# A change to a kernel

A Trainium2 kernel in raw Bass. Each change is traced through the code before it is run; then its result is given, and at the end why.

## The inputs

From the reference program:

~~~python
D_MODEL = 1024
BATCH = 1
SEQ = 256
DEPTH = 2
N_META = 16
N_A_LAYERS = DEPTH // 2
N_B_LAYERS = DEPTH - N_A_LAYERS
POOL_WINDOWS = (2, 4, 8, 16)
POOL_GROUP = D_MODEL // len(POOL_WINDOWS)
SB_HEADS = 16
SB_HEAD_DIM = D_MODEL // SB_HEADS
Q_BLOCK = 128
PEER_HEADS = 8
PEER_N_KEYS = 128
PEER_N_EXPERTS = PEER_N_KEYS * PEER_N_KEYS
PEER_TOPK = 16
PEER_QUERY_DIM = 256
PEER_HALF = PEER_QUERY_DIM // 2
PEER_CHUNK = 16
EPS = 1e-6
DEPTH_2 = 1
MEM_LEN = 256
MOBA_HEADS = 8
MOBA_HEAD_DIM = 64
MOBA_BLOCK = 256
MOBA_TOPK = 3
MOBA_Q_CHUNK = 32
RET_HEADS = 4
RET_QK_DIM = 128
RET_V_DIM = 128
RET_CHUNK = 128
ROPE_BASE = 10000.0
MEM_HEADS = 4
MEM_HEAD_DIM = 128
REL_BUCKETS = 32
REL_MAX_DIST = 2048
D_FF = 2816
CONV_WIDTH = 3
NEG_INF = -1e30
MOBA_W = MOBA_HEADS * MOBA_HEAD_DIM
RET_QK_W = RET_HEADS * RET_QK_DIM
RET_V_W = RET_HEADS * RET_V_DIM
MEM_W = MEM_HEADS * MEM_HEAD_DIM
IN_SPLIT_AT = tuple(int(s) for s in np.cumsum(IN_SIZES)[:-1])
D_IN = int(sum(IN_SIZES))
def setup_inputs(seed=0):
    out = dict(first_inputs(seed))
    for name, value in second_inputs(seed + 1).items():
        if name != "x":
            out[name + "_2"] = value
    return out
def setup_inputs(seed=0):
    import zlib
    import numpy as np
    out = dict(_drawn_inputs(seed))
    spreads = {}
    factors = {'kv_norm': 2.816,
     'k_norm': 5.648,
     'q_norm': 5.212,
     'g_mix_2': 4.879,
     'ret_gn_gain_2': 8.0,
     'g_mem_2': 8.0,
     'g_ffn_2': 14.77,
     'conv_b_2': 15.024,
     'g_final_2': 8.096,
     'rel_bias_2': 3.389}
    for name, (base, spread) in spreads.items():
        noise = np.random.default_rng([zlib.crc32(name.encode()), seed]).standard_normal(out[name].shape)
        drawn = base * np.exp(spread * noise) if base else spread * noise
        out[name] = jnp.asarray(drawn.astype(out[name].dtype))
    for name, factor in factors.items():
        out[name] = (out[name] * factor).astype(out[name].dtype)
    return out
~~~

## The kernel

This version passes the check below. Parts that the changes do not touch are left out, as marked.

~~~python
from contextlib import ExitStack
import numpy as np
import concourse.bass as bass
from concourse import mybir
D = 1024
SEQ = 256
META = 16
LTOK = SEQ + META
DC = D // 128
EPS = 1e-6
NEG = -1e30
EXPERTS = 128 * 128
# ... lines 13 to 16 left out
RET_DK = 128
# ... lines 18 to 68 left out
for _name, _n in [("mix0", 8), ("mix1", 8), ("kvn", 8), ("gmix", 8), ("gmem", 8), ("gffn", 8),
                  ("knorm", 1), ("qnorm", 1), ("convb", 44), ("convw", 132)]:
    COL[_name] = _at
    _at += _n
NCOL = _at
CST = {}
_at = 0
for _name, _n in [("ident", 128), ("tri", 128), ("ones", 128), ("iota", 16), ("sel", 16), ("valid", 384)]:
    CST[_name] = _at
    _at += _n
# ... lines 79 to 85 stand in the diff
NCS2 = _at
def program(nc, xin, metain, units, cols, cst, cs2, poolm, bc_rows, peer_u, peer_v, mem, rel, out):
    fp32 = mybir.dt.float32
    bf16 = mybir.dt.bfloat16
# ... lines 90 to 96 left out
    with ctx:
# ... lines 98 to 100 left out
        def S(name):
            if name not in sems:
                sems[name] = ctx.enter_context(nc.semaphore(name))
            return sems[name]
# ... lines 105 to 124 left out
        with ExitStack() as shared:
            r0 = shared.enter_context(nc.sbuf_tensor("ring_r", [128, R * 1024], fp32r))
            r1 = shared.enter_context(nc.sbuf_tensor("a1_r", [128, A1W], fp32r))
            r2 = shared.enter_context(nc.sbuf_tensor("a2_r", [128, A2W], fp32r))
            r3 = shared.enter_context(nc.sbuf_tensor("late_r", [128, 4096], fp32r))
        wring = sb("wring", [128, R, 1024])
        a1 = sb("a1", [128, A1W])
# ... lines 132 to 134 left out
        late = sb("late", [128, 4096])
        free2 = [0]
        def take2(n, at=None):
# ... lines 138 to 152 left out
        SMALL = free2[0]
# ... lines 154 to 196 left out
        keys0 = late[:, 0:2048]
        kept = late[:, :].rearrange("p (n d) -> p n d", d=1024)
        early = sb("early", [128, 896])
        tsb = sb("tsb", [128, 32])
        bcG = late[:, 2688:3200]
        oh2 = late[:, 3200:3712]
        def cs2_(name, a=0, n=128):
            at = CS2[name] + a
# ... lines 205 to 215 stand in the diff
        free2[0] = SMALL
        xH, xL = [r2[:, o:o + 2048].rearrange("p (c t) -> p c t", t=SEQ) for o in (SMALL, SMALL + 2048)]
        take2(4096)
        w_hi = [r2[:, SMALL + 4096 + i * 1024:SMALL + 5120 + i * 1024] for i in range(WH)]
# ... lines 220 to 222 left out
        pw = take2(2048).rearrange("p (b n) -> p b n", b=2)
        spare = take2(1024)
        mrg = [a2[:, 0:1024], spare]
        memx = pw
        up_cv = a2[:, pw_at:pw_at + 1024].rearrange("p (b k t) -> p b k t", b=2, k=2)
        aT = a2[:, pw_at + 1024:pw_at + 1536].rearrange("p (b t) -> p b t", b=2)
        kmT = h[:, 2, :].rearrange("p (j t) -> p j t", t=SEQ)
        vmem = hn[:, 2, :].rearrange("p (t d) -> p t d", t=2)
        keys1 = [h[:, 2, :], hn[:, 2, :]]
        xflat = xT[:, :, :].rearrange("p c t -> p (c t)")
        zs = [[xflat[:, 0:1024], xflat[:, 1024:2048]], [a1[:, 4096 - 1024:4096], a1[:, 11264:12288]],
              [hn[:, 0, :], hn[:, 1, :]]]
        bcL = bcF[:, :]
        ps = ctx.enter_context(nc.psum_tensor("ps", [128, 8, 512], fp32))
# ... lines 237 to 285 left out
        IN_T = [8, 9, 10, 11, 12, 13, 14, 15, 0, 1, 2, 3, 4, 5, 6, 7, 16, 17, 18, 19]
# ... lines 287 to 295 left out
            return 16 + SLOTS <= n < 16 + 3 * SLOTS and (n - 16) % SLOTS < ACT_FROM and (n - 16) % SLOTS % 3 == 0
        pe_slots, dve_slots, act_slots = [0], [0], [0]
        for n in range(16 + 4 * SLOTS):
            pe_slots.append(pe_slots[-1] + (not on_dve(n)))
# ... lines 300 to 305 stand in the diff
            return slice(a * 512, (a + 1) * 512)
        block = ctx.enter_context(nc.Block())
        @block.sync
        def _(sp):
            for t, (c0, P) in enumerate(TILES[:2]):
                sp.dma_start(h[:, t, :], xin[c0:c0 + P, :]).then_inc(S("ld_h"), 16)
            sp.dma_start(h[0:META, 2, :], metain).then_inc(S("ld_h"), 16)
            sp.dma_start(poolP.rearrange("p g s t -> p (g s t)"), poolm).then_inc(S("ld_p"), 16)
            sp.dma_start(cstc[:, :], cst).then_inc(S("ld_c"), 16)
            sp.dma_start(colc[:, :], cols).then_inc(S("ld_c"), 16)
            for n in range(N_RING):
                if n == 2:
                    sp.dma_start(bcP, bc_rows[2:3, :].to_broadcast([128, D])).then_inc(S("ld_s"), 16)
                    sp.dma_start(bcF[:, :], bc_rows[0:1, :].to_broadcast([128, D])).then_inc(S("ld_f"), 16)
                    for m in range(2):
                        sp.dma_start(keys0[:, m * 1024:(m + 1) * 1024], units[KEYS0 + m, :, :]).then_inc(S("ld_k"), 16)
                if n == U0["wqA"]:
                    sp.dma_start(early[:, 0:128], cs2[:, CS2["flip"]:CS2["flip"] + 128]).then_inc(S("ld_e"), 16)
                    sp.dma_start(early[:, 128:896], cs2[:, CS2["bucket"]:NCS2]).then_inc(S("ld_e"), 16)
# ... lines 325 to 331 stand in the diff
                    sp.dma_start(bcL, bc_rows[4:5, :].to_broadcast([128, D])).then_inc(S("ld_s"), 16)
                if n == U0["oA"]:
                    sp.wait_ge(S("turned"), AT["kvA"][3] + 2)
                    for m in range(2):
                        sp.dma_start(keys1[m], units[KEYS1 + m, :, :]).then_inc(S("ld_k"), 16)
                if n == U0["mem_k"]:
                    sp.wait_ge(S("eidx"), tk_number(1, 1, 4))
                    sp.dma_start(memx[:, :, :], mem.rearrange("(t p) d -> p t d", p=128)).then_inc(S("ld_mem"), 16)
                if n in early_at:
                    sp.dma_start(early_at[n], units[in_dram[n], :, :]).then_inc(loaded(n)[0], 16)
                    continue
                if n in KEPT:
                    if n < U0["wqB"]:
                        sp.wait_ge(S("sc0_pe"), PEER_H + 1)
                        sp.dma_start(weights(n)[:, 0, :], units[in_dram[n], :, :]).then_inc(S("kept"), 16)
                    continue
                i = ring_no[n]
                if i >= R:
                    sp.wait_ge(S("w_used"), ring_units[i - R] + 1)
                sp.dma_start(wring[:, i % R, :], units[in_dram[n], :, :]).then_inc(S(f"w{i % R}"), 16)
            for t in range(2):
                for a in range(2):
                    sp.wait_ge(S("fin"), 2 * t + a + 1)
                    sp.dma_start(out[t * 128:(t + 1) * 128, half(a)], hn[:, t, half(a)]).then_inc(S("stored"), 16)
            sp.wait_ge(S("stored"), 64)
# ... lines 357 to 401 left out
        def _(pe):
            owed = {}
            def claim(*banks):
                for b in banks:
                    if b in owed:
                        pe.wait_ge(*owed.pop(b))
            def owe(sem, val, *banks):
                for b in banks:
                    owed[b] = (S(sem), val)
# ... lines 411 to 474 left out
            pe.wait_ge(S("pw"), 2)
# ... lines 476 to 604 left out
            def front(i, bg):
# ... lines 606 to 666 left out
                tokens_out(lambda c, c0, P: xTq[:, c, :], [i], DC, "q_raw", first=i,
                           between=lambda c: at("q", c, DC, "qe"))
# ... lines 669 to 681 left out
                tokens_out(lambda c, c0, P: oT[:, c, 0:P], [i], DC, "wo_h", first=i,
                           between=lambda c: at("o", c, DC, "oe"))
# ... lines 684 to 691 left out
            def stick(i, tick):
# ... lines 693 to 705 left out
                def after(p):
                    n = 8 * i + p
                    sp_ = t_of(p, nk * 256).rearrange("p (r k n) -> p r k n", r=2, k=nk)
                    pe.wait_ge(S("sp"), n + 1)
# ... lines 710 to 718 left out
                def values(p):
                    n = 8 * i + p
                    w_ = z_of(p, nk * 256).rearrange("p (r k n) -> p r k n", r=2, k=nk)
# ... lines 722 to 754 left out
            def by_parts(dst, x, w, start, stop):
                for m, (a, b) in enumerate([(x[0], w[0]), (x[0], w[1]), (x[1], w[0])]):
                    last = nc.tensor.matmul(dst, a, b, start=start and m == 0, stop=stop and m == 2)
                return last
            def split_cols_unit(b, xs, second=None):
                wh, wl = split_unit()
                claim(b)
                for c in range(DC):
                    if c == 4 and second:
                        pe.wait_ge(S("x_low"), second)
                    e = slice(c * 128, (c + 1) * 128)
# ... lines 766 to 779 stand in the diff
                if c == 0:
                    claim(b0, b0 + 1, b0 + 2, b0 + 3)
                wh, wl = split_unit()
                for t in range(2):
                    for j in range(2):
                        e = slice(j * 512, (j + 1) * 512)
                        last = by_parts(ps[:, b0 + 2 * t + j, :], [x[:, t * 128:(t + 1) * 128] for x in lhs(c)],
# ... lines 787 to 790 left out
            def split_tokens_apart(lhs, cs, chunks, b0, ready=None):
                parts = []
                if cs[0] == 0:
                    claim(b0, b0 + 1, b0 + 2, b0 + 3)
                for t in range(2):
                    if ready:
                        pe.wait_ge(S("x_low"), ready + t)
                    for i, c in enumerate(cs):
# ... lines 799 to 801 left out
                        for j in range(2):
                            e = slice(j * 512, (j + 1) * 512)
                            last = by_parts(ps[:, b0 + 2 * t + j, :], [x[:, t * 128:(t + 1) * 128] for x in lhs(c)],
# ... lines 805 to 809 left out
            def turn(src, t, b0, chunks, sem):
# ... lines 811 to 847 left out
                last = nc.tensor.matmul(ps[:, j, :], cs2_("flip"),
                                        pw.rearrange("p b n -> p (b n)")[:, j * 512:(j + 1) * 512],
                                        start=True, stop=True)
# ... lines 851 to 856 left out
            def ahead(i, t):
                n, u, b0 = SPLIT0 + i, i % 4, (0, 4)[i // 4]
# ... lines 859 to 863 left out
                if u == 0:
                    claim(b0 + t)
                for c in range(2):
                    e = slice(c * 512, (c + 1) * 512)
                    last = by_parts(ps[:, b0 + t, :], [x[:, 2 * u + c, t * 128:t * 128 + 128] for x in (xH, xL)],
# ... lines 869 to 877 left out
            for i in range(AHEAD):
                if i == 2:
                    pe.wait_ge(S("x_low"), X_PARTS["n2B"] + 2)
# ... lines 881 to 899 stand in the diff
                claim(b)
                nc.tensor.matmul(ps[:, b, 0:256], qkT[:, 12 + hd, 0:128], qkT[:, 8 + hd, :], start=True, stop=True)
                nc.tensor.matmul(ps[:, b, 256:384], qkT[:, 12 + hd, 128:256], qkT[:, 8 + hd, 128:256],
                                 start=True, stop=True).then_inc(S("rs_pe"), 1)
                owe("rs_sb", hd + 1, b)
            def ret_values():
                pe.wait_ge(S("vr_ev"), 2)
                pe.wait_ge(S("rs_sb"), 4)
                claim(6, 7)
                for hd in range(4):
                    e = slice(hd * 128, hd * 128 + 128)
                    sT = mrg[hd // 2][:, (hd % 2) * 384:(hd % 2) * 384 + 384]
                    nc.tensor.matmul(ps[:, 6, e], sT[:, 0:128], vtok[:, 1, 0, e], start=True, stop=True)
                    nc.tensor.matmul(ps[:, 7, e], sT[:, 128:256], vtok[:, 1, 0, e], start=True, stop=False)
                    nc.tensor.matmul(ps[:, 7, e], sT[:, 256:384], vtok[:, 1, 1, e], start=False, stop=True)\
                        .then_inc(S("ry_pe"), 1)
                owe("ry_ps", 1, 6, 7)
            def soft_s(n):
                b = n % 2
                claim(b)
                if n < 8:
                    c, r = n // 2, slice(64 * (n % 2), 64 * (n % 2) + 64)
                    nc.tensor.matmul(ps[:, b, 0:128], qkT[r, c, 0:128], qkT[r, 4 + c, 0:128], start=True, stop=True)
                    nc.tensor.matmul(ps[:, b, 128:384], qkT[r, c, 128:256], qkT[r, 4 + c, :], start=True, stop=True)\
                        .then_inc(S("ss_pe"), 1)
                else:
                    for t in range(2):
                        last = nc.tensor.matmul(ps[:, b, t * 256:(t + 1) * 256],
                                                qkT[:, 16 + n - 8, t * 128:(t + 1) * 128], kmT[:, n - 8, :],
                                                start=True, stop=True)
# ... lines 930 to 936 stand in the diff
                if n < 8:
                    order = [(0, 0), (1, 128), (2, 256)]
                else:
                    order = [(0, 0), (2, 128), (1, 256), (3, 384)]
                for src, dst in order:
                    last = nc.tensor.transpose(ps[:, b, dst:dst + 128], p_[:, src * 128:(src + 1) * 128], ident)
# ... lines 943 to 973 stand in the diff
                    ret_values()
                if j == 18:
                    soft_s(0)
            for n in range(12):
# ... lines 978 to 990 stand in the diff
            soft_o(11)
            for k, after in enumerate([("y_low", 8), ("yr_low", 2), ("y_low", 12)]):
                pe.wait_ge(S(after[0]), after[1])
# ... lines 994 to 1003 left out
            merged = lambda c: (xH[:, c, :], xL[:, c, :])
# ... lines 1005 to 1015 left out
            for j in range(2 * FFC):
                split_cols_unit(j % 6, (xH, xL), X_PARTS["n3"] + 4 if j == 0 else None)
# ... lines 1018 to 1025 left out
        def _(act):
# ... lines 1027 to 1038 left out
            def t_out(tag, tiles, dst, scale=1.0, tb=6):
                for n, t in enumerate(tiles):
                    c0, P = TILES[t]
                    act.wait_ge(S("turned"), AT[tag][3] + n + 1)
                    nc.scalar.activation(dst(c0, P), ps2(tb).rearrange("p (c n) -> p c n", n=128)[:, :, 0:P],
                                         ACT.Copy, scale=scale).then_inc(S("turned_out"), 1)
            def tokens_ev(units_done, tiles, dst, sem, func=ACT.Copy, b0=0):
                act.wait_ge(S("w_used"), units_done)
                for n, t in enumerate(tiles):
                    nc.scalar.activation(dst(t), ps2(b0 + 2 * n, TILES[t][1]), func).then_inc(S(sem), 1)
# ... lines 1049 to 1063 left out
            def coef(t, k, n):
                c, p = slice(k % 8, k % 8 + 1), pe_slots[n]
                act.wait_ge(S("gelu"), n + 1)
                nc.scalar.activation(cga[:, c], gel[:, c], ACT.Copy, scale=gates[t][:, k:k + 1]).then_inc(S("cga"), 1)
# ... lines 1068 to 1071 left out
                nc.scalar.activation(diag[:, p % ND, 0:W], unit_mat, ACT.Copy, scale=cga[:, c]).then_inc(S("diag_a"), 1)
# ... lines 1073 to 1081 left out
            def x_row(t):
                nc.scalar.activation(ps2(4), hT(t), ACT.Copy).then_inc(S("x_row"), 1)
            def y_out(t, m):
                act.wait_ge(S("y_pe"), m)
                nc.scalar.activation(hh(t), ps2(META_BANK if t == 2 else 6, TILES[t][1]), ACT.Copy).then_inc(S("y"), 1)
# ... lines 1087 to 1100 left out
            def scores_out(hd, tiles):
                e = slice(256 * hd, 256 * hd + 256)
                for t in tiles:
                    if t == 2:
                        nc.scalar.activation(s_meta[0:META, e], ps[0:META, 3, 0:256], ACT.Copy).then_inc(S("scM"), 1)
# ... lines 1106 to 1156 left out
            def front(i, bg):
# ... lines 1158 to 1163 left out
                def rstd_64(sums, ln, n, done):
                    act.preload_act_table_set("natural_log_exp_and_others")
                    nc.scalar.activation(sums, sums, ACT.Ln, bias=eps[:, :], scale=1.0 / 64).then_inc(S(ln), 1)
                    act.wait_ge(S(ln), n)
                    nc.scalar.activation(sums, sums, ACT.Exp, scale=-0.5).then_inc(S(done), 1)
# ... lines 1169 to 1194 left out
                for n, t in enumerate(kvt):
                    P, k0 = TILES[t][1], (256 if t == 2 else 128 * t)
                    act.wait_ge(S("kt_pe"), 2 * i + n + 1)
                    nc.scalar.activation(kT[:, :, k0:k0 + P], ps2((2, 0)[n]).rearrange("p (c n) -> p c n", n=128)[:, :, 0:P],
                                         ACT.Copy, scale=gcol("knorm")).then_inc(S("k_norm"), 1)
# ... lines 1200 to 1210 left out
                def query_raw(b):
                    act.wait_ge(S("w_used"), U0["wq" + X] + 4 * b + 4)
                    nc.scalar.activation(s_sb1[:, 512 * b:512 * b + 512], ps[:, b, :], ACT.Copy).then_inc(S("q1_raw"), 1)
# ... lines 1214 to 1235 left out
            def stick(i, tick):
# ... lines 1237 to 1244 left out
                def weights(p):
                    n = 8 * i + p
                    w_ = z_of(p, nk * 256)
                    act.wait_ge(S("dd"), n + 1)
                    nc.scalar.activation(w_, w_, ACT.Exp).then_inc(S("w"), 1)
                def out_(p):
                    n = 8 * i + p
                    act.wait_ge(S("o_pe"), n + 1)
                    nc.scalar.activation(oT[:, p, :], ps[:, 3, 384:512], ACT.Copy).then_inc(S("o_ev"), 1)
# ... lines 1254 to 1271 left out
            def w_high(n):
                if SPLIT0 <= n < N_RING:
# ... lines 1274 to 1276 left out
                    nc.scalar.activation(high(n), weights(n)[:, 0, :], ACT.Copy).then_inc(S("w_high"), 1)
            def x_high(tag, t, c0=0, c1=DC, done=1):
                act.wait_ge(S("turned_out"), AT[tag][3] + done)
                nc.scalar.activation(xH[:, c0:c1, t * 128:(t + 1) * 128],
                                     xT[:, c0:c1, t * 128:(t + 1) * 128], ACT.Copy).then_inc(S("x_high"), 1)
# ... lines 1282 to 1295 left out
            for j in range(4):
                bg.to(SIDE["mem_k"] + 3 * (j + 1))
                act.wait_ge(S("w_used"), U0["mem_k"] + j + 1)
                nc.scalar.activation(kmT[:, j, :], ps[:, j % 2, 0:256], ACT.Copy).then_inc(S("km_ev"), 1)
            bg.to(SIDE["trev"])
            act.wait_ge(S("w_used"), U0["mem_v"] + 4)
            for t in range(2):
                nc.scalar.activation(vmem[:, t, :], ps[:, 2 + t, :], ACT.Copy).then_inc(S("vm_ev"), 1)
            bg.to(SIDE["n2"])
            act.wait_ge(S("trev_sb"), 1)
            act.dma_start(trev_d, pw[0:8, 0, 0:384]).then_inc(S("trev_d"), 16)
# ... lines 1307 to 1314 left out
            bg.to(SIDE["flip"] + 3)
            act.wait_ge(S("flip_pe"), 1)
            nc.scalar.activation(biasT.rearrange("p h y -> p (h y)"), ps[:, 0:4, :].rearrange("p b n -> p (b n)"),
                                 ACT.Copy).then_inc(S("bias"), 1)
# ... lines 1319 to 1330 left out
            def in_v(k, name, b0, sem, func=ACT.Copy):
                act.wait_ge(S("w_used"), U0[name] + 4)
                for t in range(2):
                    nc.scalar.activation(vtok[:, k, t, :], ps[:, b0 + t, :], func).then_inc(S(sem), 1)
# ... lines 1335 to 1340 left out
                w_high(SPLIT0 + i)
            in_v(0, "va", 6, "va_ev")
            n0 = U0["qr"]
# ... lines 1344 to 1350 stand in the diff
                act.wait_ge(S("nmx"), n + 1)
                if n >= 2:
                    act.wait_ge(S("pt_pe"), n - 1)
                if n < 8:
                    spans, src, scale = [(0, 128), (128, 384)], p_, 1.0
                else:
                    spans, src, scale = [(0, 256), (256, 512)], ps[:, n % 2, :], RET_DK ** -0.5
                for t, (a, b) in enumerate(spans):
                    col = 8 * (n % 2) + t
# ... lines 1360 to 1371 stand in the diff
                    c, r = n // 2, slice(64 * (n % 2), 64 * (n % 2) + 64)
                    dst = yH[r, 0, c, :]
# ... lines 1374 to 1380 stand in the diff
                w_high(n0 + 2 * n + 2)
                if n == 0:
                    act.wait_ge(S("var_ready"), AT["ry"][1] + 1)
                    nc.scalar.activation(tsb[:, 16:24], tsb[:, 16:24], ACT.Ln).then_inc(S("k_ln"), 1)
                    act.wait_ge(S("k_ln"), 3)
                    nc.scalar.activation(tsb[:, 16:24], tsb[:, 16:24], ACT.Exp, scale=-0.5).then_inc(S("std_ready"), 1)
# ... lines 1387 to 1390 left out
                if n:
                    soft_oev(n - 1)
                if n in YR_AT:
# ... lines 1394 to 1406 stand in the diff
            for k in range(3):
                for c in range(4):
                    w_high(n0 + 4 * k + c + 2)
                    if c < 2:
                        act.wait_ge(S("z_ev"), 4 * k + 4)
                        nc.scalar.activation(zs[k][c], zs[k][c], ACT.Sigmoid).then_inc(S("z_sig"), 1)
            for t in range(2):
                act.wait_ge(S("mg_pe"), t + 1)
                nc.scalar.activation(xH[:, :, t * 128:(t + 1) * 128],
                                     ps2(4 + 2 * t).rearrange("p (c n) -> p c n", n=128), ACT.Copy)\
# ... lines 1417 to 1422 left out
            for t in range(2):
                for a in range(2):
                    act.wait_ge(S("out_h"), 2 * t + a + 1)
                    square_half(h[:, t, half(a)], t, a, 17 + t)
# ... lines 1427 to 1433 left out
            def a_high(j):
                act.wait_ge(S("a_T"), j + 1)
                nc.scalar.activation(aH[:, j, :], aT[:, j % 2, :], ACT.Copy).then_inc(S("a_high"), 1)
            n0 = U0["up"]
            for j in range(FFC):
                for k in range(2):
# ... lines 1440 to 1444 left out
                    nc.scalar.activation(up_cv[:, j % 2, k, :], ps[:, (2 * j + k) % 6, 0:256], ACT.Identity,
                                         scale=gcol("convw", 88 + m), bias=gcol("convb", m)).then_inc(S("cv0"), 1)
# ... lines 1447 to 1460 left out
        def _(dve):
# ... lines 1462 to 1471 left out
            def rstd(tag, src, dst, n_wait, width):
                if n_wait:
                    dve.wait_ge(S("squared"), AT[tag][0] + n_wait)
                v.tensor_scalar(dst, src, 1.0 / width, EPS, ALU.mult, ALU.add).then_inc(S("var_ready"), 1)
# ... lines 1476 to 1509 left out
            for u in range(2):
                dve.wait_ge(*loaded(u))
                w4 = weights(u)[:, 0, :].rearrange("p (g c d) -> p g c d", g=2, c=2)
                v.tensor_tensor(w4, w4, bcP[:, 512 * u:512 * u + 512].rearrange("p (g d) -> p g d", g=2)
                                .unsqueeze(2).to_broadcast([128, 2, 2, 256]), ALU.mult).then_inc(S("pw"), 1)
# ... lines 1515 to 1740 left out
            def stick(i, tick):
# ... lines 1742 to 1754 left out
                def softplus(p):
# ... lines 1756 to 1758 left out
                    v.scalar_tensor_tensor(t_, z_, 0.0, t_, ALU.max, ALU.add).then_inc(S("sp"), 1)
# ... lines 1760 to 1783 left out
            def w_low(n):
                if SPLIT0 <= n < N_RING:
                    dve.wait_ge(S("w_high"), n - SPLIT0 + 1)
                    v.tensor_tensor(low(n), weights(n)[:, 0, :], high(n), ALU.subtract).then_inc(S("w_low"), 1)
            def x_low(t):
                e = slice(t * 128, (t + 1) * 128)
                dve.wait_ge(S("x_high"), 1)
                v.tensor_tensor(xL[:, :, e], xT[:, :, e], xH[:, :, e], ALU.subtract).then_inc(S("x_low"), 1)
# ... lines 1792 to 1819 left out
            def scaled_halves(t, col):
                for a in range(2):
                    v.tensor_scalar(hn[:, t, half(a)], h[:, t, half(a)], rs[:, col:col + 1], None, ALU.mult)\
# ... lines 1823 to 1828 left out
            def x_low_half(tag, t, a, done):
                e = slice(t * 128, (t + 1) * 128)
                dve.wait_ge(S("x_high"), X_PARTS[tag] + done)
                v.tensor_tensor(xL[:, 4 * a:4 * a + 4, e], xT[:, 4 * a:4 * a + 4, e], xH[:, 4 * a:4 * a + 4, e],
                                ALU.subtract).then_inc(S("x_low"), 1)
            dve.wait_ge(S("vsum"), pe_slots[16 + 4 * SLOTS])
            v.tensor_copy(h[:, 1, half(1)], ps[:, 7, :]).then_inc(S("y"), 1)
            dve.wait_ge(S("squared"), AT["n2B"][0] + 1)
            v.tensor_copy(h[:, 1, half(0)], ps[:, 6, :]).then_inc(S("y"), 1)
# ... lines 1838 to 1845 left out
            def c2(name, a=0, n=256):
                return cs2_(name, a, n)
            def rotate(j):
# ... lines 1849 to 1856 stand in the diff
                dve.wait_ge(S("rs_pe"), hd + 1)
                v.tensor_tensor(mrg[hd // 2][:, (hd % 2) * 384:(hd % 2) * 384 + 384], ps[:, 4 + hd % 2, 0:384],
                                c2("decay", 384 * hd, 384), ALU.mult).then_inc(S("rs_sb"), 1)
            y3 = hn[:, 0, :].rearrange("p (g e) -> p g e", e=128)
# ... lines 1861 to 1866 left out
            for t in range(2):
                dve.wait_ge(S("sg"), t + 1)
                v.tensor_tensor(vtok[:, 2, t, :], ps[:, 4 + t, :], vtok[:, 2, t, :], ALU.mult).then_inc(S("gr_ev"), 1)
# ... lines 1870 to 1875 stand in the diff
                    rotate(j - 3)
                if 12 <= j < 16:
                    decayed(j - 12)
# ... lines 1879 to 1886 left out
            def soft_l(n):
                p_ = pw[:, n % 2, :]
# ... lines 1889 to 1906 left out
            def soft_n(n):
                p_ = pw[:, n % 2, :]
# ... lines 1909 to 1919 left out
            def soft_y(n):
                dve.wait_ge(S("y_high"), n + 1)
                if n < 8:
                    c, r = n // 2, slice(64 * (n % 2), 64 * (n % 2) + 64)
                    hi, lo = yH[r, 0, c, :], yL[r, c, :]
# ... lines 1925 to 1931 stand in the diff
            link(v.tensor_reduce(var, q3, AX, ALU.add))
            v.tensor_scalar(var, var, 1.0 / 128, EPS, ALU.mult, ALU.add).then_inc(S("var_ready"), 1)
            for n in range(12):
                w_low(n0 + 2 * n + 2)
                soft_n(n)
                if n - 1 in YR_AT:
# ... lines 1938 to 1944 stand in the diff
                w_low(n0 + 2 * n + 3)
                if n:
                    soft_y(n - 1)
# ... lines 1948 to 1952 left out
                if n == 2:
                    dve.wait_ge(S("gr_ev"), 2)
                    for t in range(2):
                        v.tensor_tensor(y4[:, t, :], y4[:, t, :], vtok[:, 2, t, :], ALU.mult).then_inc(S("x_ready"), 1)
            soft_y(11)
            n0 = U0["br"]
            for k in range(3):
                for c in range(4 if k < 2 else 2):
                    w_low(n0 + 4 * k + c + 2)
                for t in range(2):
# ... lines 1963 to 1971 left out
                    if k == 0:
                        v.tensor_tensor(mrg[t], P2, zs[k][t], ALU.mult).then_inc(S("br0_ps"), 1)
                    else:
                        v.tensor_tensor(zs[k][t], P2, zs[k][t], ALU.mult).then_inc(S(f"br{k}_ps"), 1)
# ... lines 1976 to 1983 left out
            for t in range(2):
                e = slice(t * 128, (t + 1) * 128)
                dve.wait_ge(S("x_high"), X_PARTS["mg"] + 1 + t)
                v.tensor_tensor(xL[:, :, e], ps2(4 + 2 * t).rearrange("p (c n) -> p c n", n=128), xH[:, :, e],
                                ALU.subtract).then_inc(S("x_low"), 1)
# ... lines 1989 to 1992 left out
            def add_t(n, sem, t, units_done, b0):
# ... lines 1994 to 2058 left out
def _n(w):
# ... lines 2060 to 2062 left out
def _pack_units(a):
# ... lines 2064 to 2066 left out
    up = np.stack([_t(w_up[:, :DFF]), _t(w_up[:, DFF:])], axis=1).reshape(-1, 128, 1024)
    keys = [a["peer_keys"][l].reshape(2, 8, 128, 128).transpose(0, 3, 1, 2).reshape(2, 128, 1024) for l in range(2)]
    kv, wq = a["w_kv"], a["peer_wq"]
    front = [_n(kv[:, :D]), _n(kv[:, D:]), _n(a["w_q"][0]), _n(a["w_o"][0]), _t(wq[1]), keys[1]]
    parts = [
        a["pool_w"][0].reshape(2, 2, 2, 128, 256).transpose(0, 3, 1, 2, 4).reshape(2, 128, 1024),
# ... lines 2073 to 2076 left out
        _n(a["w_br_attn_2"][0]), _n(a["w_br_ret_2"][0]), _n(a["w_br_mem_2"][0]), _n(a["w_out_2"][0]), up,
        _n(a["w_down_2"][0])]
    return np.ascontiguousarray(np.concatenate(parts, axis=0))
def _cols(v):
    return v.reshape(-1, 128).T
def _pack_cols(a):
    two = lambda g: np.concatenate([g, g]).reshape(128, 1)
    cw = a["conv_w_2"][0]
    return np.ascontiguousarray(np.concatenate(
        [_cols(a["norm_mix"][0]), _cols(a["norm_mix"][1]), _cols(a["kv_norm"]), _cols(a["g_mix_2"][0]),
         _cols(a["g_mem_2"][0]), _cols(a["g_ffn_2"][0]), two(a["k_norm"]), two(a["q_norm"][0]),
         _cols(a["conv_b_2"][0]), _cols(cw[0]), _cols(cw[1]), _cols(cw[2])], axis=1))
def _constants():
    f = np.float32
    i = np.arange(128)
    valid = np.zeros((128, 384), f)
    future = np.where(i[:, None] < i[None, :], 0.0, NEG)
    valid[:, 128:256] = future
    valid[META:, 256:384] = NEG
    c1 = [np.eye(128), (i[:, None] >= i[None, :]), np.ones((128, 128)), np.tile(np.arange(16), (128, 1)),
# ... lines 2097 to 2103 stand in the diff
    sin = np.concatenate([-np.sin(ang), np.sin(ang)]).astype(f)
    scale = f(RET_DK ** -0.5)
    decay = np.zeros((128, 4, 384))
    for hd in range(4):
        lg = np.log1p(-2.0 ** (-5.0 - hd))
        for a, (j0, i0, n) in {0: (0, 0, 256), 256: (128, 128, 128)}.items():
            diff = (i0 + np.arange(n))[None, :] - (j0 + i)[:, None]
            decay[:, hd, a:a + n] = np.where(diff >= 0, np.exp(lg * np.maximum(diff, 0)), 0.0)
    dist = 255 - np.arange(384)
    d = np.maximum(dist, 1).astype(f)
    large = 16 + (np.log(d / f(16)) / f(np.log(2048 / 16)) * f(16)).astype(np.int32)
    bucket = np.where(dist < 16, np.maximum(dist, 0), np.minimum(large, 31))
    hot = np.zeros((128, 384))
    hot[bucket, np.arange(384)] = 1.0
# ... lines 2118 to 2124 stand in the diff
        for t in range(LTOK):
            lo = max(0, t - w + 1)
            pool[g, lo:t + 1, t] = 1.0 / min(t + 1, w)
            pool[g, t, t] -= 1.0
    pool = pool[:, order][:, :, order]
    poolm = np.zeros((128, 4, 3, LTOK), f)
    for s, (c0, P) in enumerate(TILES):
        poolm[0:P, :, s, :] = pool[:, c0:c0 + P, :].transpose(1, 0, 2)
    return cst, cs2, poolm.reshape(128, -1)
def kernel(**inputs):
    import concourse.bacc as bacc
    from concourse.bass_utils import run_bass_kernel_spmd
    a = {k: np.asarray(v) for k, v in inputs.items()}
    cst, cs2, poolm = _constants()
    bc = np.zeros((5, D), np.float32)
    bc[0], bc[1], bc[2] = a["norm_ffn"][0], a["norm_ffn"][1], a["pool_scale"][0]
    bc[3, 0:512], bc[4] = a["ret_gn_gain_2"][0], a["g_final_2"]
    arrays = {
        "xin": a["x"][0], "metain": a["meta_tokens"], "units": _pack_units(a), "cols": _pack_cols(a),
        "cst": cst, "cs2": cs2, "poolm": poolm, "bc_rows": bc,
        "peer_u": a["peer_u"].reshape(2 * EXPERTS, D), "peer_v": a["peer_v"].reshape(2 * EXPERTS, D),
        "mem": a["mem_2"][0], "rel": a["rel_bias_2"]}
    arrays = {k: np.ascontiguousarray(v) for k, v in arrays.items()}
# ... lines 2148 to 2150 left out
    args.append(nc.dram_tensor("result", (SEQ, D), mybir.dt.float32, kind="ExternalOutput").ap())
# ... lines 2152 to 2154 left out
~~~

## The check

Each version is built for the chip and then run in the instruction-level simulator with its race detector on. The run must end, and the outputs must be finite and agree with the reference within bounds. A version can fail by a data race, a semaphore race, a deadlock, NaN or inf, wrong values, a read of memory that it has not written, or a refusal by the build. The simulator fills memory that was never written with NaN and refuses most reads of bytes that still belong to an earlier tile.

## Change 1, to the kernel above

~~~diff
--- before.py
+++ after.py
@@ -79,7 +79,7 @@
 NCST = _at
 CS2 = {}
 _at = 0
-for _name, _n in [("swap", 128), ("flip", 128), ("cosq", 256), ("sinq", 256), ("cosk", 256), ("sink", 256),
+for _name, _n in [("flip", 128), ("cosq", 256), ("sinq", 256), ("cosk", 256), ("sink", 256),
                   ("decay", 4 * 384), ("bucket", 384), ("future", 384)]:
     CS2[_name] = _at
     _at += _n
@@ -205,11 +205,11 @@
             if name in ("flip", "bucket", "future"):
                 at -= CS2["flip"] if name == "flip" else CS2["bucket"] - 128
                 return early[:, at:at + n]
-            at -= 0 if name == "swap" else 128
             return late[:, at:at + n]
         qkT = a1[:, 0:5120].rearrange("p (j t) -> p j t", t=SEQ)
         yL = r1[:, 0:5120].rearrange("p (j t) -> p j t", t=SEQ)
         vtok = a1[:, 5120:8192].rearrange("p (k t d) -> p k t d", k=3, t=2)
+        turned_sides = a1[:, 12288:13312].rearrange("p (n t) -> p n t", t=SEQ)
         yH = r1[:, 8192:11264].rearrange("p (k c t) -> p k c t", k=3, c=4)
         aH, aL = [r1[:, o:o + FFC * SEQ].rearrange("p (j t) -> p j t", t=SEQ) for o in (0, FFC * SEQ)]
         WH = 3
@@ -300,6 +300,8 @@
             dve_slots.append(dve_slots[-1] + on_dve(n))
             act_slots.append(act_slots[-1] + on_act(n))
         META_BANK = 2
+        Z_BANKS = [(3, 5), (6, 7)]
+        YR_BANKS = (6, 7)
         X_PARTS = {"n2A": 0, "n2B": 1, "mg": 3, "n3": 5}
         COL2 = {14: 21, 17: 22, 18: 23, 19: 24, 20: 25}
         def half(a):
@@ -325,7 +327,6 @@
                     sp.dma_start(tsb[0:32, 0:8], rel).then_inc(S("ld_e"), 16)
                 if n == SPLIT0 + R + AHEAD:
                     sp.wait_ge(S("w_used"), SPLIT0 + AHEAD)
-                    sp.dma_start(late[:, 0:128], cs2[:, 0:128]).then_inc(S("ld_m"), 16)
                     sp.dma_start(late[:, 128:2688], cs2[:, CS2["cosq"]:CS2["bucket"]]).then_inc(S("ld_m"), 16)
                     sp.dma_start(bcG, bc_rows[3:4, 0:512].to_broadcast([128, 512])).then_inc(S("ld_m"), 16)
                 if n == U0["in_z"]:
@@ -766,14 +767,16 @@
                     last = by_parts(ps[:, b, 0:SEQ], (wh[:, e], wl[:, e]), [x[:, c, :] for x in xs],
                                     c == 0, c == DC - 1)
                 used(last)
-            def split_halves_unit(u, b0):
+            def split_halves_unit(u, banks, between=None):
                 if u == 0:
-                    claim(b0, b0 + 1)
+                    claim(*banks)
                 wh, wl = split_unit()
                 for c in range(2):
                     e = slice(c * 512, (c + 1) * 512)
+                    if c and between:
+                        between()
                     for t in range(2):
-                        last = by_parts(ps[:, b0 + t, :], [x[:, 2 * u + c, t * 128:t * 128 + 128] for x in (xH, xL)],
+                        last = by_parts(ps[:, banks[t], :], [x[:, 2 * u + c, t * 128:t * 128 + 128] for x in (xH, xL)],
                                         (wh[:, e], wl[:, e]), u + c == 0, u + c == 4)
                 used(last)
             def split_tokens_unit(lhs, c, chunks, b0):
@@ -881,19 +884,11 @@
                 used(ahead(i, 1))
             owe("vr_ev", 2, 0, 1)
             for u in range(2, 4):
-                split_halves_unit(u, 4)
+                split_halves_unit(u, (4, 5))
             owe("gr_ev", 2, 4, 5)
             for u in range(4):
-                split_halves_unit(u, 6)
+                split_halves_unit(u, (6, 7))
             owe("va_ev", 2, 6, 7)
-            def swap(j):
-                b = 4 + j % 2
-                pe.wait_ge(S("iT_ev"), j + 1)
-                pe.wait_ge(S("ld_m"), 48)
-                claim(b)
-                nc.tensor.matmul(ps[:, b, 0:256], cs2_("swap"), qkT[:, 8 + j, :], start=True, stop=True)\
-                    .then_inc(S("sw_pe"), 1)
-                owe("rot_ps", j + 1, b)
             def ret_scores(hd):
                 b = 4 + hd % 2
                 pe.wait_ge(S("rot"), 4 + hd + 1)
@@ -930,7 +925,7 @@
                     last.then_inc(S("ss_pe"), 1)
                 owe("ss_ps", n + 1, b)
             def soft_t(n):
-                b = 2 + n % 2
+                b = 2
                 p_ = pw[:, n % 2, :]
                 pe.wait_ge(S("pn"), n + 1)
                 claim(b)
@@ -943,31 +938,32 @@
                 last.then_inc(S("pt_pe"), 1)
                 owe("pt_ev", n + 1, b)
             def soft_o(n):
-                b = 4 + n % 2
+                o = 256 * (n % 2)
                 pT_ = pw[:, n % 2, 512:1024]
                 pe.wait_ge(S("pt_ev"), n + 1)
-                claim(b)
+                if n == 0:
+                    claim(4)
+                if n >= 2:
+                    pe.wait_ge(S("y_low"), n - 1)
                 if n < 8:
                     r = slice(64 * (n % 2), 64 * (n % 2) + 64)
                     v = slice(n * 64, n * 64 + 64)
-                    nc.tensor.matmul(ps[r, b, 0:256], vtok[:, 0, 0, v], pT_[:, 0:256], start=True, stop=False)
-                    nc.tensor.matmul(ps[r, b, 128:256], vtok[:, 0, 1, v], pT_[:, 256:384], start=False, stop=True)\
+                    nc.tensor.matmul(ps[r, 4, o:o + 256], vtok[:, 0, 0, v], pT_[:, 0:256], start=True, stop=False)
+                    nc.tensor.matmul(ps[r, 4, o + 128:o + 256], vtok[:, 0, 1, v], pT_[:, 256:384], start=False, stop=True)\
                         .then_inc(S("so_pe"), 1)
                 else:
                     v = slice((n - 8) * 128, (n - 8) * 128 + 128)
-                    nc.tensor.matmul(ps[:, b, 0:256], vmem[:, 0, v], pT_[:, 0:256], start=True, stop=False)
-                    nc.tensor.matmul(ps[:, b, 0:256], vmem[:, 1, v], pT_[:, 256:512], start=False, stop=True)\
+                    nc.tensor.matmul(ps[:, 4, o:o + 256], vmem[:, 0, v], pT_[:, 0:256], start=True, stop=False)
+                    nc.tensor.matmul(ps[:, 4, o:o + 256], vmem[:, 1, v], pT_[:, 256:512], start=False, stop=True)\
                         .then_inc(S("so_pe"), 1)
-                owe("y_low", n + 1, b)
-            def z_unit(u):
-                split_halves_unit(u % 4, 6)
+                owe("y_low", n + 1, 4)
+            def z_unit(u, between=None):
+                split_halves_unit(u % 4, Z_BANKS[u // 4 % 2], between)
                 if u % 4 == 3:
-                    owe("z_ev", 2 * (u // 4) + 2, 6, 7)
+                    owe("z_ev", 2 * (u // 4) + 2, *Z_BANKS[u // 4 % 2])
             for j in range(20):
                 split_cols_unit(j % 4, (xH, xL))
                 owe("iT_ev", j + 1, j % 4)
-                if 2 <= j < 10:
-                    swap(j - 2)
                 if 11 <= j < 15:
                     ret_scores(j - 11)
                 if j == 17:
@@ -978,13 +974,16 @@
                 if n < 11:
                     soft_s(n + 1)
                 z_unit(2 * n)
-                soft_t(n)
-                z_unit(2 * n + 1)
+                if n < 11:
+                    z_unit(2 * n + 1)
+                    soft_t(n)
+                else:
+                    z_unit(2 * n + 1, lambda: soft_t(n))
                 if n:
                     soft_o(n - 1)
                 if n in YR_AT:
                     t = YR_AT.index(n)
-                    b = 2 + (n + 1) % 2
+                    b = YR_BANKS[t]
                     pe.wait_ge(S("x_ready"), AT["yr"][2] + t + 1)
                     turn(hn[:, 0, half(t)], t, b, 4, "yr_pe")
                     owe("yr_low", t + 1, b)
@@ -1344,7 +1343,13 @@
             for j in range(20):
                 w_high(n0 + j + 2)
                 act.wait_ge(S("w_used"), n0 + j + 1)
-                nc.scalar.activation(qkT[:, IN_T[j], :], ps[:, j % 4, 0:256], ACT.Copy).then_inc(S("iT_ev"), 1)
+                i = nc.scalar.activation(qkT[:, IN_T[j], :], ps[:, j % 4, 0:256], ACT.Copy)
+                if j < 8:
+                    if j >= 4:
+                        act.wait_ge(S("rot_in"), j - 3)
+                    nc.scalar.activation(turned_sides[0:64, j % 4, :], ps[64:128, j % 4, 0:256], ACT.Copy)
+                    i = nc.scalar.activation(turned_sides[64:128, j % 4, :], ps[0:64, j % 4, 0:256], ACT.Copy)
+                i.then_inc(S("iT_ev"), 1)
             act.preload_act_table_set("natural_log_exp_and_others")
             def soft_e(n):
                 p_ = pw[:, n % 2, :]
@@ -1360,12 +1365,11 @@
                     nc.scalar.activation(p_[:, a:b], src[:, a:b], ACT.Exp, bias=nmx[:, col:col + 1], scale=scale,
                                          accum_out=nmx[:, col + 2:col + 3]).then_inc(S("pe_"), 1)
             def soft_tev(n):
-                b = 2 + n % 2
                 w_ = 384 if n < 8 else 512
                 act.wait_ge(S("pt_pe"), n + 1)
                 if n >= 2:
                     act.wait_ge(S("so_pe"), n - 1)
-                nc.scalar.activation(pw[:, n % 2, 512:512 + w_], ps[:, b, 0:w_], ACT.Copy).then_inc(S("pt_ev"), 1)
+                nc.scalar.activation(pw[:, n % 2, 512:512 + w_], ps[:, 2, 0:w_], ACT.Copy).then_inc(S("pt_ev"), 1)
             def soft_oev(n):
                 act.wait_ge(S("so_pe"), n + 1)
                 if n < 8:
@@ -1374,7 +1378,7 @@
                 else:
                     r = slice(0, 128)
                     dst = yH[:, 2, n - 8, :]
-                nc.scalar.activation(dst, ps[r, 4 + n % 2, 0:256], ACT.Copy).then_inc(S("y_high"), 1)
+                nc.scalar.activation(dst, ps[r, 4, 256 * (n % 2):256 * (n % 2) + 256], ACT.Copy).then_inc(S("y_high"), 1)
             n0 = U0["in_z"]
             soft_e(0)
             for n in range(12):
@@ -1394,13 +1398,14 @@
                     t = YR_AT.index(n)
                     act.wait_ge(S("yr_pe"), t + 1)
                     nc.scalar.activation(yH[:, 1, :, t * 128:(t + 1) * 128],
-                                         ps[:, 2 + (n + 1) % 2, :].rearrange("p (c n) -> p c n", n=128), ACT.Copy)\
+                                         ps[:, YR_BANKS[t], :].rearrange("p (c n) -> p c n", n=128), ACT.Copy)\
                         .then_inc(S("yr_high"), 1)
                 if n % 2:
                     m = n // 2
                     act.wait_ge(S("w_used"), n0 + 4 * m + 4)
                     for t in range(2):
-                        nc.scalar.activation(zs[m // 2][t][:, (m % 2) * 512:(m % 2 + 1) * 512], ps[:, 6 + t, :], ACT.Copy)\
+                        nc.scalar.activation(zs[m // 2][t][:, (m % 2) * 512:(m % 2 + 1) * 512],
+                                             ps[:, Z_BANKS[m % 2][t], :], ACT.Copy)\
                             .then_inc(S("z_ev"), 1)
             soft_oev(11)
             n0 = U0["br"]
@@ -1849,8 +1854,8 @@
                 x_ = qkT[:, 8 + j, :]
                 k_ = "q" if j < 4 else "k"
                 tmp = oh2[:, (j % 2) * 256:(j % 2) * 256 + 256]
-                dve.wait_ge(S("sw_pe"), j + 1)
-                v.tensor_tensor(tmp, ps[:, 4 + j % 2, 0:256], c2("sin" + k_), ALU.mult).then_inc(S("rot_ps"), 1)
+                dve.wait_ge(S("iT_ev"), j + 1)
+                v.tensor_tensor(tmp, turned_sides[:, j % 4, :], c2("sin" + k_), ALU.mult).then_inc(S("rot_in"), 1)
                 link(v.tensor_tensor(x_, x_, c2("cos" + k_), ALU.mult))
                 v.tensor_tensor(x_, x_, tmp, ALU.add).then_inc(S("rot"), 1)
             def decayed(hd):
@@ -1870,6 +1875,7 @@
             for i in (10, 11, 12, 13):
                 w_low(SPLIT0 + i)
             n0 = U0["qr"]
+            dve.wait_ge(S("ld_m"), 32)
             for j in range(20):
                 w_low(n0 + j + 2)
                 if 3 <= j < 11:
@@ -1925,7 +1931,7 @@
                 else:
                     r = slice(0, 128)
                     hi, lo = yH[:, 2, n - 8, :], yL[:, 16 + n - 8, :]
-                v.tensor_tensor(lo, ps[r, 4 + n % 2, 0:256], hi, ALU.subtract).then_inc(S("y_low"), 1)
+                v.tensor_tensor(lo, ps[r, 4, 256 * (n % 2):256 * (n % 2) + 256], hi, ALU.subtract).then_inc(S("y_low"), 1)
             n0 = U0["in_z"]
             soft_l(0)
             link(v.tensor_tensor(q3, y3, y3, ALU.mult))
@@ -1938,7 +1944,7 @@
                     t = YR_AT.index(n - 1)
                     dve.wait_ge(S("yr_high"), t + 1)
                     v.tensor_tensor(yL[:, 8:12, t * 128:(t + 1) * 128],
-                                    ps[:, 2 + n % 2, :].rearrange("p (c n) -> p c n", n=128),
+                                    ps[:, YR_BANKS[t], :].rearrange("p (c n) -> p c n", n=128),
                                     yH[:, 1, :, t * 128:(t + 1) * 128], ALU.subtract).then_inc(S("yr_low"), 1)
                 if n < 11:
                     soft_l(n + 1)
@@ -2097,7 +2103,6 @@
           (i[:, None] % META == np.arange(META)[None, :]), valid]
     cst = np.concatenate([np.asarray(x, f) for x in c1], axis=1)
     half = RET_DK // 2
-    swap = np.roll(np.eye(128), half, axis=1)
     inv = f(10000.0) ** (-np.arange(half, dtype=f) / f(half))
     ang = (np.arange(SEQ, dtype=f)[None, :] * inv[:, None]).astype(f)
     cos = np.concatenate([np.cos(ang), np.cos(ang)]).astype(f)
@@ -2118,7 +2123,7 @@
     fut = np.zeros((128, 384))
     fut[:, dist < 0] = NEG
     cs2 = np.concatenate([np.asarray(x, f) for x in
-                          [swap, np.eye(128)[::-1], cos, sin, cos * scale, sin * scale, decay.reshape(128, -1), hot, fut]], axis=1)
+                          [np.eye(128)[::-1], cos, sin, cos * scale, sin * scale, decay.reshape(128, -1), hot, fut]], axis=1)
     order = np.concatenate([np.arange(META, LTOK), np.arange(META)])
     pool = np.zeros((4, LTOK, LTOK))
     for g, w in enumerate((2, 4, 8, 16)):
~~~

### Trace

1. The diff, in order.
 - `CS2` loses `swap`; `cs2_` loses its offset; the constant array loses `swap`.
 - `turned_sides` is new: `a1[:, 12288:13312]`, four slots of 256.
 - `Z_BANKS` and `YR_BANKS` are new.
 - One `ld_m` DMA goes.
 - `split_halves_unit` takes a bank pair and a `between` call.
 - PE `swap(j)` goes, with `sw_pe` and `rot_ps`.
 - `soft_t` uses bank 2 only; `soft_o` uses halves of bank 4.
 - z uses banks (3,5) and (6,7) in turn; the yr turns use banks 6 and 7.
 - ACT makes half-swapped copies for j < 8, gated by `rot_in`; its evacuations follow the banks.
 - DVE `rotate` reads `turned_sides`; DVE waits `ld_m` 32.

2. Constants. `flip` is now at 0, `cosq` at 128 and `bucket` at 128 + 1024 + 1536 = 2688. The DMA `late[:, 128:2688]` takes `cs2[:, 128:2688]`, 2560 columns each side. `cs2_("cosq")` returns `late[:, 128:...]`. Of the early names, `flip` subtracts `CS2["flip"]` and `bucket` and `future` subtract `CS2["bucket"] - 128`, as the load places them. The concatenation drops the same first 128 columns, so layouts agree.

3. Does `ld_m` still reach its wait? Two DMAs give 32, and the new wait is 32. SP gates them on `w_used >= SPLIT0 + AHEAD`, and the units before that use lows that DVE makes before `n0 = U0["qr"]`. The printed order has no cycle. Everything DVE later reads from `late` follows this wait.

4. The swap. `np.roll(eye, 64, axis=1)` exchanges the partition halves. ACT writes `turned_sides[0:64]` from `ps[64:128]` and the reverse, starting at 0 and 64, in fp32. This is the same permutation, and ACT may read PSUM and write SBUF. Both DVE inputs of the multiply start at partition 0. `A1W` is in a line left out, so the upper bound of the slice is not visible.

5. Slot reuse and `iT_ev`. For j < 8 the increment sits on the last of three ACT instructions, and that queue is strict FIFO, so bank j % 4 is not released before all three reads. At j = 4 ACT waits `rot_in >= 1`, which rotate(0) gives at DVE j = 3 after `w_low(n0 + 5)`. Its high was made at ACT j = 3. At j = 7 the wait is 4, from rotate(3) at DVE j = 6, needing `w_high(n0 + 8)` of ACT j = 6. All are earlier, so the ring does not lock. The slot overwritten at j is that of rotate(j − 4), and count j − 3 covers it.

6. Removed swap on PE. Banks 4 and 5 keep the debt `gr_ev` 2 until `ret_scores` claims them. `ret_scores(0)` waits `rot` 5, which follows q 0–3 and k 0. The wait on `sw_pe` was replaced by `iT_ev`, and no printed waiter on `rot_ps` remains.

7. z banks. `z_unit(0)` claims 3 (owed `iT_ev` 20) and 5 (owed `rs_sb` 4). `z_unit(4)` at n = 2 claims 6 and 7 (owed `ry_ps` 1). ACT reads `Z_BANKS[m % 2]` after `w_used n0 + 4m + 4`: m = 0 at n = 1, m = 5 at n = 11. The indices match PE's `u // 4 % 2`.

8. Do the yr turns meet an open z group in 6 and 7? That group is open or freshly closed for n = 2, 3, 6, 7, 10, 11. `YR_AT` is in a line left out. For n = 4 and 5, for example, `z_ev` 4 is already given at ACT n = 3, and z at n = 6 waits `yr_low`, which DVE gives after `soft_n(6)`. Such values work; the printed lines do not give the list, so no finding rests on it.

9. `soft_t` in one bank. `soft_t(n)` claims bank 2 on `pt_ev` n. `soft_tev(n-1)` needs `so_pe` n − 2, which is `soft_o(n-3)` from PE trip n − 2. No cycle. At n = 11 `between` runs `soft_t(11)` inside unit 23; it writes bank 2 while the open group is in 6 and 7. `pn` 12 comes from DVE trip 11, whose `w_low(n0 + 24)` needs only unit 21's slot, if `WH` = 3 gates it.

10. `soft_o` accumulation bits. Each group's `start=True` clears the written bits of the whole of bank 4 in its quadrants, as the Trainium skill's PSUM page states. The previous group has already stopped and its data remains, so the sums survive.

11. Is bank 4 free of readers when `soft_o(n)` writes it? Only n = 0 claims. For n >= 2 the wait is `y_low >= n - 1`, which proves `soft_y(n-2)` and not `soft_y(n-1)`. For n < 8 neighbours lie on partitions 0–63 and 64–127, hence different quadrants. n = 8 writes all partitions while n = 7 is read on 64–127.
 For n = 8, `soft_o(8)` runs in PE trip 9 after `soft_t(9)`, which waits `pn` 10. DVE gives that in trip 9, after `soft_y(7)` of trip 8, and `soft_y(7)` itself waited `y_high` 8. So n = 8 is ordered by another route, and every `soft_o(k)` issued in trip k + 1 is covered alike.

12. The last trip. `soft_o(11)` stands after the loop, with no `soft_t(12)` ahead of it. Its waits are `pt_ev` 12 and `y_low` 10. The second proves only `soft_y(9)`. The first comes from `soft_tev(11)`. In the ACT loop the printed tail from `soft_oev(n - 1)` on contains no `soft_tev`, so that call must sit in the few lines left out before it; thus `pt_ev` 12 does not prove `soft_oev(10)`.
 `soft_oev(10)` reads `ps[:, 4, 0:256]` after `so_pe` 11, and `soft_y(10)` reads the same columns on DVE later still. `soft_o(11)` writes `ps[:, 4, 256:512]` on all 128 partitions.

13. Could another wait close it? On PE, `soft_o(10)` is followed directly by `soft_o(11)`, unless 11 is in `YR_AT`; the claim that would wait on `y_low` 11 runs only for n = 0. Before the change, n = 10 and 11 used banks 4 and 5. Now the columns are disjoint but bank and quadrants are the same. The Trainium skill's PSUM page states that a TensorE write beside a ScalarE or VectorE read of one bank and quadrant collides even at disjoint columns, and must be guarded by bank. This pair is unguarded.

14. After the loop. Bank 4 stays owed on `y_low` 12 and bank 5 on `z_ev` 10, so later claims are guarded. The branch waits on `y_low` 8, `yr_low` 2 and `y_low` 12 keep their counts.

15. Weighing. Constants, rotation, z banks and semaphore counts agree. `A1W` and `YR_AT` are unseen and carry no verdict. The one fault the printed lines show is `soft_o(11)` writing bank 4 while `soft_oev(10)` and `soft_y(10)` may read it. Values would stay right if only bytes were compared, so a pass remains possible. The forecast is a PSUM bank conflict.

Verdict before the run: it fails with a data race (chance of passing: 43 in 100).

### Result

The version failed with a data race.

~~~text
PsumBankConflict: PSUM bank conflict (core 0): Activation READ(ps) and the earlier PE WRITE(ps) both use PSUM bank 4, partitions 0-31, and nothing orders them: the earlier instruction is PE instruction #3033 and engine Activation is only synchronized with PE instructions through #3031.
Prior Instruction I-9455 :  PE Matmult out=[dt.float32@ps_set+2304:[[4096, 128], [1, 256]]] in=[dt.float32@a2_set+12560:[[13840, 128], [1, 256]], dt.float32@hn_set+2944:[[3072, 128], [1, 128]]] start_tensor_calc=False stop_tensor_calc=True tile_size=(128, 128) tile_position=(0, 0)  update:S[so_pe]++1
Current Instruction I-15590 : ACT Activation wait:S[so_pe]>=11 out=[dt.float32r@a1_r_set+10752:[[14336, 128], [1, 256]]] in=[dt.float32@ps_set+2048:[[4096, 128], [1, 256]], 0, 1, 0] func=ActivationFunctionType.Copy  update:S[y_high]++1
~~~

## Trying a fix

Steps 12 and 13 found this fault. `ps_set+2304` is the PE write, the second matmul of `soft_o(11)`; `ps_set+2048` is the Activation read, `soft_oev(10)` after `so_pe` 11. Both use bank 4. `soft_o(n)` must wait for `soft_y(n-1)`, hence `y_low` n.

~~~diff
--- before.py
+++ after.py
@@ -944,6 +944,6 @@
                 if n == 0:
                     claim(4)
-                if n >= 2:
-                    pe.wait_ge(S("y_low"), n - 1)
+                if n:
+                    pe.wait_ge(S("y_low"), n)
                 if n < 8:
                     r = slice(64 * (n % 2), 64 * (n % 2) + 64)
~~~

`y_low` n proves `soft_y(n-1)`, which itself waited for `soft_oev(n-1)`, so both readers of bank 4 are finished. Through n = 10 the `pn` wait already implies that count. For n = 11, `soft_y(10)` needs `soft_o(10)` and weight units PE has already freed, so no cycle shows. The remaining risk is the bank handover to the branch matmuls, partly in left-out lines, though their claims follow the new debts. A pass is likely. Chance of passing: 90 in 100.

The patched version passed the check.

The run confirms that waiting on `y_low` n, in place of n - 1, cures the fault; the patched version was not run on a chip. The halves of bank 4 stay. The rule on banks and quadrants asks for a wait on `soft_y(n-1)` only from n = 8 on: for n from 1 to 7 the write of `soft_o(n)` and the reads of `soft_o(n-1)`'s result lie in different quadrants, as step 11 says. For n from 1 to 10 the order was there already, so what goes is the overlap of `soft_o(11)` with the reads of `soft_o(10)`'s result. That the weight units are free before `soft_y(10)` rested on left-out lines; the run ended without a deadlock.

## Why change 1 failed

The Trainium skill's PSUM page gives the deciding rule: a TensorE write and a ScalarE or VectorE read of one bank and quadrant collide even at disjoint columns, and the colliding read mostly gets wrong data. On hardware that would follow whenever the two overlap in time. Before the change, `b = 4 + n % 2` with `claim(b)` put neighbouring results in different banks and guarded each reuse.

The trace in hindsight. The forecast was right, and steps 12 and 13 decided it. Step 12 rested on left-out lines for where `soft_tev` is called; the message agrees with that placing. The `soft_y(10)` read that step 12 names was unordered too, though not reported; the wait on `y_low` n covers it. Step 4 left `A1W` open: the message shows rows of 14336 for `a1_r`, so the slice up to 13312 fits. Step 8 left `YR_AT` open; the patched version keeps those turns and passes. The trace named no other fault.

To carry over. When results that alternated between two PSUM banks are packed into halves of one bank, check that each new write waits for the last reader of the other half wherever the two share a 32-partition quadrant, and trace the final call after the loop separately, since the waits that ordered the earlier trips may not precede it.
